# A change to a kernel

A Trainium2 kernel in raw Bass. Each change is traced through the code before it is run; then its result is given, and at the end why.

## The inputs

From the reference program:

~~~python
D_MODEL = 1024
BATCH = 1
SEQ = 512
DEPTH = 2
DEC_BATCH = 8
DEC_SEQ = 4
PAST_LEN = 4096
PAGE_SIZE = 128
HEAD_DIM = 64
GROUP_W = D_MODEL // 4
N_GH = GROUP_W // HEAD_DIM
D_MIX = 4 * GROUP_W
N_MEM = 256
XA_HEADS = 4
XA_HEAD_DIM = D_MODEL // XA_HEADS
D_FF = 4 * D_MODEL
CONV_W = 4
RGLRU_C = 8.0
RW_DECAY_RANK = D_MODEL // 16
RW_A_RANK = D_MODEL // 16
RW_GATE_RANK = D_MODEL // 8
RWKV_W = 3 * GROUP_W + RW_DECAY_RANK + RW_A_RANK + RW_GATE_RANK
MLSTM_W = 4 * GROUP_W + 2 * N_GH
RET_W = 4 * GROUP_W
RGLRU_W = 2 * GROUP_W
N_IN = MLSTM_W + RET_W + RGLRU_W + RWKV_W
CHUNK = 64
ROPE_BASE = 10000.0
ALPHA = (2.0 * DEPTH) ** 0.25
BETA = (8.0 * DEPTH) ** -0.25
LN_EPS = 1e-5
HEAD_EPS = 1e-6
RWKV_GN_EPS = 64e-5
kernel_name = 'hymba_mlstm_retnet_rglru_rwkv7_decoder_step'
F32 = jnp.float32
~~~

The reference program's inputs, by name, type and shape:

~~~text
x_prompt: float32 [1, 512, 1024]
x_sample: float32 [8, 4, 1024]
state_mlstm_C: float32 [2, 8, 4, 64, 64]
state_mlstm_n: float32 [2, 8, 4, 64]
state_mlstm_m: float32 [2, 8, 4]
state_ret: float32 [2, 8, 4, 64, 64]
state_rglru_h: float32 [2, 8, 256]
state_rglru_conv: float32 [2, 8, 3, 256]
state_rwkv_S: float32 [2, 8, 4, 64, 64]
state_rwkv_shift: float32 [2, 8, 1024]
cache_mem_k: float32 [2, 8, 256, 4, 256]
cache_mem_v: float32 [2, 8, 256, 4, 256]
mem_prompt: float32 [1, 256, 1024]
ln_in_g: float32 [1024]
ln_in_b: float32 [1024]
w_in: float32 [2, 1024, 3592]
mlstm_b_i: float32 [2, 4]
mlstm_b_f: float32 [2, 4]
mlstm_g: float32 [2, 256]
ret_g: float32 [2, 256]
conv_w: float32 [2, 4, 256]
conv_b: float32 [2, 256]
rg_w_a: float32 [2, 4, 64, 64]
rg_b_a: float32 [2, 256]
rg_w_x: float32 [2, 4, 64, 64]
rg_b_x: float32 [2, 256]
rg_lam: float32 [2, 256]
rwkv_mu: float32 [2, 1024]
rwkv_w0: float32 [2, 256]
rwkv_w2: float32 [2, 64, 256]
rwkv_a0: float32 [2, 256]
rwkv_a2: float32 [2, 64, 256]
rwkv_g2: float32 [2, 128, 256]
rwkv_k_k: float32 [2, 256]
rwkv_k_a: float32 [2, 256]
rwkv_r_k: float32 [2, 4, 64]
rwkv_lnx_g: float32 [2, 256]
rwkv_lnx_b: float32 [2, 256]
w_out: float32 [2, 1024, 1024]
ln1_g: float32 [2, 1024]
ln1_b: float32 [2, 1024]
xa_wq: float32 [2, 1024, 1024]
xa_wk: float32 [2, 1024, 1024]
xa_wv: float32 [2, 1024, 1024]
xa_wo: float32 [2, 1024, 1024]
ln2_g: float32 [2, 1024]
ln2_b: float32 [2, 1024]
w_up: float32 [2, 1024, 4096]
w_down: float32 [2, 4096, 1024]
ln3_g: float32 [2, 1024]
ln3_b: float32 [2, 1024]
~~~

## The kernel

This version passes the check below. Parts that the changes do not touch are left out, as marked.

~~~python
from contextlib import ExitStack
import concourse.bass as bass
from concourse import mybir
F32 = mybir.dt.float32
ALU = mybir.AluOpType
ACT = mybir.ActivationFunctionType
AX = mybir.AxisListType
P = 128
D = 1024
KC = D // P
DEPTH = 2
SEQ = 512
NB = 8
TS = 4
NS = NB * TS
NT = SEQ + NS
H = 4
HD = 64
FF = 4 * D
FC = FF // P
NMEM = 256
W512 = 512
# ... lines 23 to 27 left out
QSCALE = HD ** -0.5
# ... lines 29 to 37 left out
SLABS_IN = [(2056, 16), (2568, 20), (3080, 24), (0, 0), (512, 4), (1032, 8), (1544, 12)]
# ... lines 39 to 46 left out
def constants():
# ... lines 48 to 74 left out
    ds = np.zeros((P, H, NS))
# ... lines 76 to 79 left out
    hp = 2 * np.arange(2)[None, :] + (p // 64)[:, None]
# ... lines 81 to 94 left out
    sp = np.zeros((P, 2, P))
    sg = np.zeros((P, H, P))
    for h in range(H):
        for pr in range(2):
# ... lines 99 to 115 left out
    table, at, n = [], {}, 0
# ... lines 117 to 131 left out
    def up(self, ins, name, by=1):
        ins.then_inc(self[name], by)
        self.count[name] += by
        return self.count[name]
# ... lines 136 to 140 left out
        self.sig, self.psum = sig, psum
# ... lines 142 to 145 left out
    def begin(self, pe, key, b):
        assert key not in self.turn, key
        if self.uses[b]:
            pe.wait_ge(self.sig[f"free{b}"], self.uses[b])
        self.uses[b] += 1
        self.turn[key] = (b, self.uses[b])
        return self.psum[:, b, :]
    def filled(self, ins, key):
        ins.then_inc(self.sig[f"full{self.turn[key][0]}"], 1)
    def take(self, eng, key):
        b, n = self.turn[key]
        eng.wait_ge(self.sig[f"full{b}"], n)
        return self.psum[:, b, :]
    def give(self, ins, key):
        ins.then_inc(self.sig[f"free{self.turn[key][0]}"], 1)
    def given(self, eng, key):
        b, n = self.turn[key]
        eng.wait_ge(self.sig[f"free{b}"], n)
def build(nc, A, O, table, where):
    with ExitStack() as ctx:
        def sb(name, cols):
            return ctx.enter_context(nc.sbuf_tensor(name, [P, cols], F32))
        con = sb("con", table.shape[1])
        big = sb("big", 32 * NT)
# ... lines 170 to 172 left out
        tmp = sb("tmp", TMP)
        sm = sb("sm", 96)
        psum = ctx.enter_context(nc.psum_tensor("psum", [P, 8, 512], F32))
# ... lines 176 to 181 left out
        def cols(t, at, *shape):
            n = 1
            for s in shape:
                n *= s
            v = t[:, at:at + n]
            if len(shape) == 2:
                v = v.rearrange("p (a b) -> p a b", a=shape[0])
            if len(shape) == 3:
                v = v.rearrange("p (a b c) -> p a b c", a=shape[0], b=shape[1])
            if len(shape) == 4:
                v = v.rearrange("p (a b c d) -> p a b c d", a=shape[0], b=shape[1], c=shape[2])
            return v
# ... lines 194 to 199 left out
        xk = cols(xtok, 0, 5, D)
        wring = cols(ring, 0, 2, KC, W512)
# ... lines 202 to 204 left out
        ident = const("ident")
        lnp = cols(tmp, 0, 2, D)
        yp = O["y_prompt"].rearrange("a (t p) d -> p (a t) d", p=P)
        ys = O["y_sample"].rearrange("b t d -> (b t) d")
# ... lines 209 to 217 left out
        def ln_scalar(s, sig, i, T):
            n = TILES[T][1]
            s.wait_ge(sig["ln_var"], 5 * i + T + 1)
            r = rstd[:n, T:T + 1]
            s.wait_ge(sig["s"], sig.up(s.activation(r, mv[:n, T, 1:2], ACT.Ln, bias=const("eps")[:n, 3:4]), "s"))
            sig.up(s.activation(r, r, ACT.Exp, scale=-0.5), "ln_rstd")
        def ln_pool(g, sig, i, T):
            n = TILES[T][1]
            x = xk[:n, T, :]
            if T == 0:
                g.wait_ge(sig["ln_param"], 32 * (i + 1))
            g.wait_ge(sig["ln_norm"], 5 * i + T + 1)
            g.wait_ge(sig["g"], sig.up(g.tensor_tensor(x, x, lnp[:n, 0, :], ALU.mult), "g"))
            sig.up(g.tensor_tensor(x, x, lnp[:n, 1, :], ALU.add), "ln_done")
        def turn_x_tensor(pe, bk, sig, i, T, banks):
            t0, n = TILES[T]
            pe.wait_ge(sig["ln_done"], 5 * i + T + 1)
# ... lines 235 to 239 left out
        def turn_x_scalar(s, bk, sig, i, T):
            t0, n = TILES[T]
            for g in range(2):
                ps = bk.take(s, ("xT", i, T, g)).rearrange("p (c t) -> p c t", c=4)
                bk.give(s.activation(xTv[:, 4 * g:4 * g + 4, t0:t0 + n], ps[:, :, :n], ACT.Copy), ("xT", i, T, g))
# ... lines 245 to 247 left out
        s0 = Signals(nc, ctx, "in_")
        b0 = Banks(s0, psum)
        with nc.Block() as block:
            @block.tensor
            def _(pe):
                pe.wait_ge(s0["con"], 16)
                for T in range(5):
                    turn_x_tensor(pe, b0, s0, 0, T, (2 * (T % 2), 2 * (T % 2) + 1))
            @block.scalar
            def _(s):
                s.wait_ge(s0["con"], 16)
                for T in range(5):
                    ln_scalar(s, s0, 0, T)
                for T in range(5):
                    turn_x_scalar(s, b0, s0, 0, T)
            @block.vector
            def _(v):
                v.wait_ge(s0["x"], 32)
                for T in range(5):
                    ln_vector(v, s0, 0, T)
            @block.gpsimd
            def _(g):
                for T in range(5):
# ... lines 271 to 284 stand in the diff
        bk = Banks(sig, psum)
        with nc.Fori(0, DEPTH) as l:
            N_ROW_DMAS = len(ROWS) + 2
            N_SMALL_W = 11
            N_OUT1 = []
            def slab_read(sp, n):
                if n < 7:
                    bk.take(sp, ("z", SLABS_IN[n][1] + 3, 1))
                elif n < 9:
                    bk.take(sp, ("wout", 4, n - 7))
                elif n < 13:
                    bk.take(sp, ("kv", n - 9, 1))
                elif n < 15:
                    bk.take(sp, ("q", 4 * (n - 13) + 3, 1))
                elif n < 17:
                    bk.take(sp, ("wo", 4, n - 15))
                elif n < 25:
                    bk.take(sp, ("up", 4 * (n - 17) + 3, 1))
                elif (n - 25) % 4 == 3:
                    bk.take(sp, ("down", (n - 25) // 4, 4))
                else:
                    sp.wait_ge(sig["downread"], n - 25 + 1 - (n - 25) // 4)
            def out_slab(sp, n):
                if n < 9:
                    name, r, c = "w_out", 0, n - 7
                elif n < 13:
                    name, r, c = ("xa_wk", "xa_wv")[(n - 9) // 2], 0, (n - 9) % 2
                elif n < 15:
                    name, r, c = "xa_wq", 0, n - 13
                elif n < 17:
                    name, r, c = "xa_wo", 0, n - 15
                elif n < 25:
                    name, r, c = "w_up", 0, n - 17
                else:
                    name, r, c = "w_down", (n - 25) % 4, (n - 25) // 4
                slab_read(sp, n - 2)
                sp.dma_start(wring[:, n % 2], A[name][bass.ds(l, 1), r * D:(r + 1) * D, c * W512:(c + 1) * W512]
                             .rearrange("a (c p) n -> p (a c) n", p=P)).then_inc(sig[f"slab{n % 2}"], 16)
# ... lines 323 to 342 left out
            lamc = cols(tmp, region("tmp", 6), 3, 2)
# ... lines 344 to 347 left out
            SsT = cols(tmp, region("tmp", 1024), 2, NB, HD)
# ... lines 349 to 409 left out
            def slab_pe(pe, n):
                pe.wait_ge(sig[f"slab{n % 2}"], 16 * (n // 2 + 1))
                return wring[:, n % 2, :, :]
            def after(eng, ins, name):
                eng.wait_ge(sig[name], sig.up(ins, name))
# ... lines 415 to 423 left out
            def x_product(pe, key, bank, lhsT_list):
                product(pe, key, bank, lambda k: xTv[:, k, :], lhsT_list)
# ... lines 426 to 431 left out
            SPARE = [(n, SLABS_IN[n][1] + i, half, k) for n in (4, 5, 6) for i in range(4) for half in range(2) for k in range(KC)]
# ... lines 433 to 436 left out
            def spare_products(pe, point, count, banks):
                at = HALF_DONE.get("at", 0)
                for n, f, half, k in SPARE[at:at + count]:
                    if k == 0 and half == 0 and f == SLABS_IN[n][1]:
                        slab_pe(pe, n)
                    c = HALVES[half][1]
                    if k == 0:
                        bk.begin(pe, ("z", f, half), banks[half])
                    ps = psum[:, bk.turn[("z", f, half)][0], :c.stop - c.start]
                    i = f - SLABS_IN[n][1]
                    ins = pe.matmul(ps, wring[:, n % 2, k, i * P:(i + 1) * P], xTv[:, k, c], start=(k == 0), stop=(k == KC - 1))
                    if k == KC - 1:
                        bk.filled(ins, ("z", f, half))
                HALF_DONE["at"] = min(at + count, len(SPARE))
                HALF_DONE[point] = HALF_DONE["at"] // KC
            def finish_half(pe, point, banks, upto=0):
                at = HALF_DONE["at"]
                spare_products(pe, point, max(-at % KC, KC * upto - at), banks)
# ... lines 455 to 460 stand in the diff
                    ps = bk.begin(pe, ("prow2",), 5)
                    bk.filled(pe.transpose(ps[:, :64], prow2[:64, :], ident[:64, :64]), ("prow2",))
                    pe.wait_ge(sig["Sraw"], 16 * NB)
                    for pr in range(2):
                        ps = bk.begin(pe, ("SsT", pr), 6 + pr).rearrange("p (b c) -> p b c", b=4)
# ... lines 466 to 477 stand in the diff
                    for g in range(2):
                        for f in range(2):
                            product(pe, ("rg", g, f), f, lambda k: X1[:, f, :], [wax[:, g, f, :]])
                    gemm(2)
                    gemm(3)
# ... lines 483 to 490 left out
                    x_product(pe, ("gates",), 0, [wgate[:, k, 0:36] for k in range(KC)])
# ... lines 492 to 503 left out
                    for T in range(5):
# ... lines 505 to 556 left out
                        if T < 4:
# ... lines 558 to 571 left out
                            for cc in range(2):
                                c0 = cc * 64
# ... lines 574 to 783 left out
                def _(v):
# ... lines 785 to 795 left out
                    lam = pc[:, row["rg_lam"]]
                    sig.up(stt(lamc[:, 0, :], lam, -1.0, lam, ALU.mult, ALU.max), "lam")
                    one(ts(lamc[:, 1, :], lam, -1.0, 0.0, ALU.mult, ALU.max))
                    v.wait_ge(sig["lamln"], 1)
# ... lines 800 to 900 left out
                    for T in range(5):
# ... lines 902 to 927 left out
                        if T < 4:
                            bk.given(v, ("UV", T))
                            for cc in range(2):
                                c0, cn = 64 * cc, 2 * T + cc
# ... lines 932 to 1025 left out
                    for pre in ("A", "B"):
# ... lines 1027 to 1035 left out
                        for T in range(5):
# ... lines 1037 to 1091 left out
                            else:
# ... lines 1093 to 1109 left out
                                if pre == "A":
# ... lines 1111 to 1115 left out
                                    sig.up(v.memset(sm[:, 84:85], 0.0), "oc2")
                                bk.given(v, (pre + "nd", T))
                                sig.up(v.memset(sm[:, 85:86], 0.0), pre + "h")
# ... lines 1119 to 1126 left out
                        sig.up(ins, "y" + pre)
                    bk.take(v, ("orow2",))
                    bk.give(v.tensor_copy(orow2[:36, :], psum[:36, 6, :P]), ("orow2",))
# ... lines 1130 to 1141 stand in the diff
                            for half, c in HALVES:
                                z_half(f, half, c)
                    def z_half(f, half, c):
                        fn = ACT.Sigmoid if f in (6, 7) else ACT.Silu if f in (14, 15) else ACT.Copy
                        scale = QSCALE if f in (2, 3, 10, 11) else 1.0
                        ps = bk.take(s, ("z", f, half))
                        bk.give(act(z(f)[:, c], ps[:, 0:c.stop - c.start], fn, scale=scale), ("z", f, half))
                    def spare_tiles(point):
                        while spare_read[0] < HALF_DONE[point]:
                            n, f, half, _ = SPARE[KC * spare_read[0]]
                            z_half(f, half, HALVES[half][1])
                            spare_read[0] += 1
                    spare_read = [0]
# ... lines 1155 to 1160 stand in the diff
                    for g in range(2):
                        for f in range(2):
                            both(("rg", g, f), (X2, X4)[g][:, f, :], ACT.Sigmoid, bias=prm(("rg_b_a", "rg_b_x")[g], f))
                    s.wait_ge(sig["gg3"], 1)
                    sig.up(act(T28, T28, ACT.Sigmoid), "gg4")
                    s.wait_ge(sig["lamc"], 1)
                    for f in range(2):
                        act(X5[:, f, :], X2[:, f, :], ACT.Exp, scale=lamc[:, 2, f:f + 1])
                    for f in range(2):
                        sig.up(act(X2[:, f, :], X2[:, f, :], ACT.Tanh, scale=lamc[:, 1, f:f + 1]), "ga")
                    z_tiles(2)
                    s.wait_ge(sig["t1"], 1)
                    after(s, act(X1, X1, ACT.Ln), "s")
                    sig.up(act(X1, X1, ACT.Exp, scale=0.5), "sq1")
# ... lines 1175 to 1259 left out
                    for q in range(2):
                        for pr in range(2):
                            both(("bcA", q, pr), (X2, X4)[q][:, pr, :], ACT.Copy)
                    for T in range(5):
                        n = TILES[T][1]
                        bk.given(s, ("AG", T))
                        sig.up(act(Em[:n, :, :n], Em[:n, :, :n], ACT.Exp), "AE")
# ... lines 1267 to 1272 left out
                    norm("B", z(ZQ_B, 2), X4, 0)
                @block.gpsimd
                def _(g):
                    def done(ins, name="g"):
                        after(g, ins, name)
# ... lines 1278 to 1283 stand in the diff
                            z_wait(g, 23)
                            g.wait_ge(sig["yC"], 1)
                            g.wait_ge(sig["rows"], 16 * N_ROW_DMAS)
# ... lines 1287 to 1291 left out
                        done(g.tensor_tensor(d[:, :, 1:SEQ], a[:, :, 0:SEQ - 1], a[:, :, 1:SEQ], ALU.subtract))
                        done(g.tensor_scalar(d[:, :, 0:1], a[:, :, 0:1], -1.0, None, ALU.mult))
                        for f in range(4):
                            av, dv = segs(z(20 + 4 * gr + f)), segs(z(28 + f))
                            done(g.tensor_tensor(dv[:, :, 1:TS], av[:, :, 0:TS - 1], av[:, :, 1:TS], ALU.subtract))
# ... lines 1297 to 1325 left out
                    for pre, q0 in (("A", ZQ_A), ("B", ZQ_B)):
                        if pre == "B":
                            g.wait_ge(sig["rot"], 1)
                        for T in range(5):
                            t0, n = TILES[T]
                            if T or pre == "B":
# ... lines 1332 to 1335 left out
                            if pre == "B":
# ... lines 1337 to 1340 left out
                                else:
                                    for a in range(2):
                                        r = slice(a * HD, a * HD + HD)
                                        done(g.tensor_tensor(qspad[r, :, a, :], z(q0, 2)[r, :, SEQ:], const("xi_s", 2, NS)[r], ALU.mult), "Bqs")
                @block.sync
# ... lines 1346 to 1351 stand in the diff
                            a = a.rearrange("a b (f p) -> (a b f) p", p=P)
                        elif name == "conv_w":
# ... lines 1354 to 1356 left out
                        else:
                            a = a.rearrange("a (f p) -> (a f) p", p=P)
# ... lines 1359 to 1376 stand in the diff
                    sp.dma_start(wgate[:, :, 0:4], gsrc[:, :, 0:4]).then_inc(w, 16)
                    sp.dma_start(wgate[:, :, 32:36], gsrc[:, :, 4:8]).then_inc(w, 16)
                    for i, name in enumerate(("rg_w_a", "rg_w_x")):
                        for a in range(2):
                            r = slice(a * HD, a * HD + HD)
                            src = A[name][bass.ds(l, 1)].rearrange("z (q a) i j -> a i (z q) j", a=2)[a]
                            sp.dma_start(wax[r, i, :, r], src).then_inc(w, 16)
                    for i, name in enumerate(("rwkv_w2", "rwkv_a2")):
                        sp.dma_start(wwa[i * 64:i * 64 + 64, 2 * i:2 * i + 2, :].rearrange("p f c -> p (f c)"),
                                     A[name][bass.ds(l, 1)].rearrange("a k n -> (a k) n")).then_inc(w, 16)
                    sp.dma_start(wg2.rearrange("p f c -> p (f c)"), A["rwkv_g2"][bass.ds(l, 1)].rearrange("a k n -> (a k) n")).then_inc(w, 16)
                    sp.dma_start(bif[0:4, 0:1], A["mlstm_b_i"][bass.ds(l, 1)].rearrange("a h -> h a"), allow_slow_non_contiguous=True).then_inc(w, 16)
                    sp.dma_start(bif[32:36, 1:2], A["mlstm_b_f"][bass.ds(l, 1)].rearrange("a h -> h a"), allow_slow_non_contiguous=True).then_inc(w, 16)
                    sp.dma_start(m0[0:4, :], A["state_mlstm_m"][bass.ds(l, 1)].rearrange("a b h -> h (a b)"),
                                 allow_slow_non_contiguous=True).then_inc(sig["m0"], 16)
                    for n in range(2, 7):
                        in_slab(n)
                    def put(name, src, view, waits):
                        waits()
                        sp.dma_start(view(O[name][bass.ds(l, 1)]), src, allow_slow_non_contiguous=name in ("p_m", "s_m")).then_inc(sig["out1"], 16)
# ... lines 1397 to 1404 left out
                    for b in range(NB):
                        sp.dma_start(O["s_S"][bass.ds(l, 1), b].rearrange("a h v k -> v (a h) k"),
                                     Sraw[(b % 2) * HD:(b % 2) * HD + HD, b // 2]).then_inc(sig["Sout"], 16)
                    for a in range(2):
                        sp.dma_start(O["p_S"][bass.ds(l, 1), 0].rearrange("z (q a) v k -> a v (z q) k", a=2)[a],
# ... lines 1410 to 1412 left out
                    for name, dst, sem in (("state_mlstm_C", Cs, "As"), ("state_ret", Rs, "Bs")):
                        for pr in range(2):
                            src = A[name][bass.ds(l, 1), :, 2 * pr:2 * pr + 2].rearrange("a b h k v -> (h k) (a b) v")
                            sp.dma_start(dst[:, pr], src).then_inc(sig[sem], 16)
                    out_slab(sp, 7)
                    sp.wait_ge(sig["mrows"], 1)
                    put("p_m", mcar[0:4, 3:4], lambda o: o.rearrange("a b h -> h (a b)"), lambda: None)
# ... lines 1420 to 1427 stand in the diff
                        for pr in range(2):
                            bk.given(sp, (pre + "sts", pr))
                            put(sn, ss[:, pr], lambda o: o[:, :, 2 * pr:2 * pr + 2].rearrange("a b h k v -> (h k) (a b) v"), lambda: None)
                    bk.given(sp, ("orow2",))
                    put("p_h", orow2[0:2, :], lambda o: o.rearrange("a b (f p) -> (a b f) p", p=P), lambda: None)
# ... lines 1433 to 1439 stand in the diff
            Vp = cols(big, 16 * NT + 2048, 2, D)
            Kr = cols(big, 16 * NT + 4096, 2, 2, D)
            Vr = cols(tmp, 2048, 2, 2, D)
            kpt = cols(tmp, 6144, 2, D)
            KbT = [KpT, cols(tmp, 6144, KC, NMEM)]
            memT = cols(tmp, 8192, KC, NMEM)
# ... lines 1446 to 1449 left out
            pTs = cols(tmp, 8704, 2, P)
            mx = cols(tmp, 10240, 4)
# ... lines 1452 to 1457 stand in the diff
                for T in range(5):
                    t0, n = TILES[T]
                    for half in range(2):
                        ps = bk.begin(pe, (pre, T, half), 2 * (T % 2) + half)
                        for k in range(KC):
                            ins = pe.matmul(ps[:n, :], left[k][:, t0:t0 + n], w[half][:, k, :], start=(k == 0), stop=(k == KC - 1))
                        bk.filled(ins, (pre, T, half))
                    if T >= 2:
                        turn_x_tensor(pe, bk, sig, i, T - 2, (4, 5))
            def residual(v, key, T, half):
                n = TILES[T][1]
                x = xk[:n, T, half * W512:half * W512 + W512]
# ... lines 1470 to 1472 left out
            with nc.Block() as block:
                @block.tensor
                def _(pe):
# ... lines 1476 to 1529 left out
                    for T in range(4):
# ... lines 1531 to 1540 left out
                        for hp in range(2):
                            bk.given(pe, ("pT", T, hp))
                            ps = bk.begin(pe, ("pv", T, hp), hp).rearrange("p (c t) -> p c t", c=4)
                            for c in range(4):
                                h, col = 2 * hp + c // 2, (4 * hp + c) * P
# ... lines 1546 to 1560 left out
                    for b in range(NB):
                        if b < NB - 1:
                            turn_keys(b + 1)
                        for nt in range(2):
                            for g in range(2):
                                bk.given(pe, ("KbT", b, nt, g))
                        for h in range(H):
                            for nt in range(2):
                                for c in range(2):
                                    k = 2 * h + c
                                    ins = pe.matmul(sT_ps[:, nt, h, b, :], KbT[b % 2][:, k, nt * P:(nt + 1) * P],
                                                    qT[:, k, SEQ + TS * b:SEQ + TS * b + TS], start=(c == 0), stop=(c == 1))
# ... lines 1573 to 1578 left out
                    for nt in range(2):
                        ins = pe.transpose(ps[:, nt * P:(nt + 1) * P], sTs[:, nt, :], ident)
                    bk.filled(ins, ("ss",))
                    pe.wait_ge(sig["P"], 5)
                    ps = bk.begin(pe, ("pTs",), 4)
# ... lines 1584 to 1604 stand in the diff
                @block.vector
                def _(v):
                    v.wait_ge(sig["xres"], 32)
                    for T in range(5):
                        for half in range(2):
                            residual(v, ("wout", T, half), T, half)
                        ln_vector(v, sig, 0, T)
                    for T in range(4):
                        for hp in range(2):
                            ps = bk.take(v, ("s", T, hp)).rearrange("p (a n) -> p a n", a=2)
                            if T and hp == 0:
                                v.wait_ge(sig["P"], T)
                            sig.up(v.tensor_reduce(mx[:, 2 * hp:2 * hp + 2], ps, AX.X, ALU.max, negate=True), "max")
                        v.wait_ge(sig["exp"], H * (T + 1))
                        after(v, v.reciprocal(inv, sums), "v")
                        sig.up(v.tensor_tensor(Pm, Pm, inv.unsqueeze(2).broadcast_to([P, H, NMEM]), ALU.mult), "P")
                        for hp in range(2):
                            ps = bk.take(v, ("pT", T, hp))
                            bk.give(v.tensor_copy(pT[:, 2 * hp:2 * hp + 2].rearrange("p a n t -> p (a n t)"), ps), ("pT", T, hp))
                    for b in range(NB):
                        if b >= 2:
                            v.wait_ge(sig["KbTread"], b - 1)
                        for g in range(2):
                            ps = bk.take(v, ("KbT", b, 0, g)).rearrange("p (c t) -> p c t", c=4)
                            bk.give(v.tensor_copy(KbT[b % 2][:, 4 * g:4 * g + 4, 0:P], ps), ("KbT", b, 0, g))
                    ps = bk.take(v, ("sT",))
                    bk.give(v.tensor_copy(sTs.rearrange("p n t -> p (n t)"), ps[:, 0:256]), ("sT",))
                    ps = bk.take(v, ("ss",))
                    sig.up(v.tensor_reduce(mx[:, 0:1], ps[:, 0:256], AX.X, ALU.max, negate=True), "max")
# ... lines 1634 to 1641 stand in the diff
                        ln_vector(v, sig, 1, T)
# ... lines 1643 to 1654 stand in the diff
                            bk.give(act(memT[:, 4 * g:4 * g + 4, nt * P:(nt + 1) * P], ps, ACT.Copy), ("memT", nt, g))
                    for s_ in range(4):
                        dst = kpt if s_ < 2 else Vp
                        for nt in range(2):
                            ps = bk.take(s, ("kv", s_, nt))
                            bk.give(act(dst[:, nt, (s_ % 2) * W512:(s_ % 2) * W512 + W512], ps, ACT.Copy), ("kv", s_, nt))
                        if s_ < 2:
                            turn_x_scalar(s, bk, sig, 0, 3 + s_)
                        if s_ == 2:
                            for nt in range(2):
                                for g in range(2):
                                    ps = bk.take(s, ("KpT", nt, g)).rearrange("p (c t) -> p c t", c=4)
                                    bk.give(act(KpT[:, 4 * g:4 * g + 4, nt * P:(nt + 1) * P], ps, ACT.Copy), ("KpT", nt, g))
                    for f in range(KC):
                        for part, c in HALVES:
                            ps = bk.take(s, ("q", f, part))
                            bk.give(act(qT[:, f, c], ps[:, 0:c.stop - c.start], ACT.Copy, scale=XSCALE), ("q", f, part))
                    for T in range(4):
# ... lines 1673 to 1676 left out
                        for hp in range(2):
                            s.wait_ge(sig["max"], 2 * T + hp + 1)
                            ps = bk.take(s, ("s", T, hp)).rearrange("p (a n) -> p a n", a=2)
                            for a in range(2):
                                h = 2 * hp + a
                                ins = act(Pm[:, h, :], ps[:, a, :], ACT.Exp, bias=mx[:, h:h + 1], accum_out=sums[:, h:h + 1])
                                if a == 0:
                                    sig.up(ins, "exp")
                            bk.give(ins, ("s", T, hp))
                            bk.given(s, ("s", T, hp))
                            sig.up(s.copy(sm[:, 86:87], const("eps")[:, 0:1]), "exp")
                        for hp in range(2):
                            ps = bk.take(s, ("pv", T, hp)).rearrange("p (c t) -> p c t", c=4)
                            bk.give(act(aT[:, 4 * hp:4 * hp + 4, t0:t0 + n], ps, ACT.Copy), ("pv", T, hp))
                    for b in range(NB):
                        if b >= 2:
                            s.wait_ge(sig["KbTread"], b - 1)
                        for g in range(2):
                            ps = bk.take(s, ("KbT", b, 1, g)).rearrange("p (c t) -> p c t", c=4)
                            bk.give(act(KbT[b % 2][:, 4 * g:4 * g + 4, P:2 * P], ps, ACT.Copy), ("KbT", b, 1, g))
                    s.wait_ge(sig["max"], 9)
                    ps = bk.take(s, ("ss",))
# ... lines 1699 to 1722 stand in the diff
                    out_slab(sp, 10)
                    def kv_load(name, dst, b, s_):
                        sp.dma_start(dst[:, b % 2], A[name][bass.ds(l, 1), b].rearrange("a (t p) h d -> p (a t) (h d)", p=P)).then_inc(sig[f"{s_}{b % 2}"], 16)
                    kv_load("cache_mem_v", Vr, 0, "V")
                    kv_load("cache_mem_v", Vr, 1, "V")
                    out_slab(sp, 11)
                    out_slab(sp, 12)
# ... lines 1730 to 1734 left out
                    sp.wait_ge(sig["ln_done"], 5)
                    ln_params(sp, sig, A["ln2_g"][bass.ds(l, 1)].rearrange("a n -> (a n)"), A["ln2_b"][bass.ds(l, 1)].rearrange("a n -> (a n)"))
                    for nt in range(2):
                        bk.given(sp, ("kv", 1, nt))
                    sp.dma_start(O["p_mem_k"][bass.ds(l, 1)].rearrange("a b (t p) h d -> p (a b t) (h d)", p=P), kpt).then_inc(sig["memout"], 16)
                    out_slab(sp, 13)
# ... lines 1741 to 1743 left out
                    sp.dma_start(O["p_mem_v"][bass.ds(l, 1)].rearrange("a b (t p) h d -> p (a b t) (h d)", p=P), Vp).then_inc(sig["memout"], 16)
# ... lines 1745 to 1758 left out
            with nc.Block() as block:
                @block.tensor
                def _(pe):
                    for g in range(2):
                        bk.given(pe, ("xT", 1, 4, g))
                    for n in range(8):
                        w = slab_pe(pe, 17 + n)
                        for i in range(4):
                            f = 4 * n + i
                            x_product(pe, ("up", f), f % 2, [w[:, k, i * P:(i + 1) * P] for k in range(KC)])
                    for half in range(2):
                        for ks in range(4):
                            w = slab_pe(pe, 25 + 4 * half + ks)
                            if half == 0:
                                pe.wait_ge(sig["h"], 8 * (ks + 1))
                            for T in range(5):
                                t0, n = TILES[T]
                                key = ("down", half, T)
                                if ks == 0:
                                    bk.begin(pe, key, T if half == 0 else (5 + T) % 8)
                                ps = psum[:, bk.turn[key][0], :]
                                for k in range(KC):
                                    ins = pe.matmul(ps[:n, :], hT[:, ks * KC + k, t0:t0 + n], w[:, k, :],
                                                    start=(ks == 0 and k == 0), stop=(ks == 3 and k == KC - 1))
                                if ks == 3:
                                    bk.filled(ins, key)
                                    if half == 1 and T >= 2:
                                        turn_x_tensor(pe, bk, sig, 2, T - 2, (2, 3))
                                elif T == 4:
                                    sig.up(ins, "downread")
                    turn_x_tensor(pe, bk, sig, 2, 3, (2, 3))
                    turn_x_tensor(pe, bk, sig, 2, 4, (2, 3))
                @block.vector
                def _(v):
                    for T in range(5):
                        residual(v, ("down", 0, T), T, 0)
                    for T in range(5):
                        residual(v, ("down", 1, T), T, 1)
                        ln_vector(v, sig, 2, T)
                @block.scalar
                def _(s):
                    for f in range(FC):
                        for part, c in HALVES:
                            ps = bk.take(s, ("up", f, part))
# ... lines 1803 to 1814 stand in the diff
                    for T in range(5):
                        ln_pool(g, sig, 2, T)
                @block.sync
                def _(sp):
# ... lines 1819 to 1829 stand in the diff
         ("p_S", (DEPTH, 1, H, HD, HD)), ("p_shift", (DEPTH, 1, D)),
         ("p_mem_k", (DEPTH, 1, NMEM, H, 256)), ("p_mem_v", (DEPTH, 1, NMEM, H, 256)),
# ... lines 1832 to 1834 left out
def kernel(**inputs):
# ... lines 1836 to 1839 left out
    arrays, ins, outs = {}, {}, {}
# ... lines 1841 to 1843 left out
        ins[name] = nc.dram_tensor("in_" + name, a.shape, F32, kind="ExternalInput").ap()
    table, where = constants()
    arrays["in_table"] = table
# ... lines 1847 to 1852 left out
~~~

## The check

Each version is built for the chip and then run in the instruction-level simulator with its race detector on. The run must end, and the outputs must be finite and agree with the reference within bounds. A version can fail by a data race, a semaphore race, a deadlock, NaN or inf, wrong values, a read of memory that it has not written, or a refusal by the build. The simulator fills memory that was never written with NaN and refuses most reads of bytes that still belong to an earlier tile.

## Change 1, to the kernel above

~~~diff
--- before.py
+++ after.py
@@ -271,14 +271,10 @@
                     ln_pool(g, s0, 0, T)
             @block.sync
             def _(sp):
-                sp.dma_start(con[:, :], table).then_inc(s0["con"], 16)
                 sp.dma_start(xk[:, 0:4, :], A["x_prompt"].rearrange("a (t p) d -> p (a t) d", p=P)).then_inc(s0["x"], 16)
                 sp.dma_start(xk[:NS, 4, :], A["x_sample"].rearrange("b t d -> (b t) d")).then_inc(s0["x"], 16)
                 ln_params(sp, s0, A["ln_in_g"], A["ln_in_b"])
-                sp.wait_ge(s0["ln_done"], 5)
-                sp.dma_start(yp, xk[:, 0:4, :]).then_inc(s0["y"], 16)
-                sp.dma_start(ys, xk[:NS, 4, :]).then_inc(s0["y"], 16)
-                sp.wait_ge(s0["y"], 32)
+                sp.dma_start(con[:, :], table).then_inc(s0["con"], 16)
         engines = list(nc.engines.keys())
         nc.multi_engine_barrier(engines, sems_to_clear=s0.numbers())
         sig = Signals(nc, ctx, "")
@@ -455,6 +451,12 @@
             with nc.Block() as block:
                 @block.tensor
                 def _(pe):
+                    def gemm(n):
+                        c0, f0 = SLABS_IN[n]
+                        w = slab_pe(pe, n)
+                        for i in range(4):
+                            x_product(pe, ("z", f0 + i), (f0 + i) % 2, [w[:, k, i * P:(i + 1) * P] for k in range(KC)])
+                    gemm(0)
                     pe.wait_ge(sig["rows"], 16 * N_ROW_DMAS)
                     ps = bk.begin(pe, ("prow",), 4)
                     bk.filled(pe.transpose(ps[:, :N_ROWS], prow[:N_ROWS, :], ident[:N_ROWS, :N_ROWS]), ("prow",))
@@ -466,12 +468,6 @@
                         for b4 in range(4):
                             ins = pe.transpose(ps[:, b4, :], Sraw[:, b4, 2 * pr:2 * pr + 2, :].rearrange("p a b -> p (a b)"), ident)
                         bk.filled(ins, ("SsT", pr))
-                    def gemm(n):
-                        c0, f0 = SLABS_IN[n]
-                        w = slab_pe(pe, n)
-                        for i in range(4):
-                            x_product(pe, ("z", f0 + i), (f0 + i) % 2, [w[:, k, i * P:(i + 1) * P] for k in range(KC)])
-                    gemm(0)
                     gemm(1)
                     pe.wait_ge(sig["small_w"], 16 * N_SMALL_W)
                     pe.wait_ge(sig["xc"], 1)
@@ -1130,12 +1126,10 @@
                 @block.scalar
                 def _(s):
                     act = s.activation
-                    for pr in range(2):
-                        ps = bk.take(s, ("SsT", pr))
-                        bk.give(act(SsT[:, pr].rearrange("p b v -> p (b v)"), ps, ACT.Copy), ("SsT", pr))
-                    s.wait_ge(sig["lam"], 1)
-                    after(s, act(lamc[:, 0, :], lamc[:, 0, :], ACT.Exp, scale=-1.0), "s")
-                    sig.up(act(lamc[:, 0, :], lamc[:, 0, :], ACT.Ln, bias=1.0), "lamln")
+                    def lam_decay():
+                        s.wait_ge(sig["lam"], 1)
+                        after(s, act(lamc[:, 0, :], lamc[:, 0, :], ACT.Exp, scale=-1.0), "s")
+                        sig.up(act(lamc[:, 0, :], lamc[:, 0, :], ACT.Ln, bias=1.0), "lamln")
                     def z_tiles(n):
                         f0 = SLABS_IN[n][1]
                         for f in range(f0, f0 + 4):
@@ -1155,6 +1149,10 @@
                     def both(key, dst, fn, **kw_):
                         drain(s, key, lambda ps, c: act(dst[:, c], ps, fn, **kw_))
                     z_tiles(0)
+                    for pr in range(2):
+                        ps = bk.take(s, ("SsT", pr))
+                        bk.give(act(SsT[:, pr].rearrange("p b v -> p (b v)"), ps, ACT.Copy), ("SsT", pr))
+                    lam_decay()
                     z_wait(s, 19)
                     sig.up(act(T28, z(ZG_C, 2), ACT.Square), "gg2")
                     z_tiles(1)
@@ -1278,6 +1276,7 @@
                     done(g.memset(wgate, 0.0))
                     done(g.memset(wax, 0.0))
                     done(g.memset(wwa, 0.0), "wzero")
+                    g.wait_ge(sig["y"], 32)
                     done(g.memset(dpad, 0.0))
                     for gr in range(2):
                         if gr == 0:
@@ -1346,6 +1345,17 @@
                 def _(sp):
                     def lay(name):
                         return A[name][bass.ds(l, 1)]
+                    def slab(n, src):
+                        if n >= 2:
+                            slab_read(sp, n - 2)
+                        sp.dma_start(wring[:, n % 2], src).then_inc(sig[f"slab{n % 2}"], 16)
+                    def in_slab(n):
+                        c0 = SLABS_IN[n][0]
+                        slab(n, A["w_in"][bass.ds(l, 1), :, c0:c0 + W512].rearrange("a (c p) n -> p (a c) n", p=P))
+                    in_slab(0)
+                    in_slab(1)
+                    sp.dma_start(yp, xk[:, 0:4, :]).then_inc(sig["y"], 16)
+                    sp.dma_start(ys, xk[:NS, 4, :]).then_inc(sig["y"], 16)
                     for name, (r0, k) in ROWS.items():
                         a = lay(name)
                         if name == "state_rwkv_shift" or name == "state_rglru_h":
@@ -1359,18 +1369,10 @@
                         sp.dma_start(prow[r0:r0 + k, :], a).then_inc(sig["rows"], 16)
                     sp.dma_start(prow2[0:48, :], lay("state_rglru_conv").rearrange("a b i (f p) -> (a b i f) p", p=P)).then_inc(sig["rows"], 16)
                     sp.dma_start(prow2[48:64, :], lay("state_mlstm_n").rearrange("a b (q h) d -> (a b q) (h d)", h=2)).then_inc(sig["rows"], 16)
+                    sp.wait_ge(sig["y"], 32)
                     for b in range(NB):
                         src = A["state_rwkv_S"][bass.ds(l, 1), b].rearrange("a h v k -> v (a h) k")
                         sp.dma_start(Sraw[(b % 2) * HD:(b % 2) * HD + HD, b // 2], src).then_inc(sig["Sraw"], 16)
-                    def slab(n, src):
-                        if n >= 2:
-                            slab_read(sp, n - 2)
-                        sp.dma_start(wring[:, n % 2], src).then_inc(sig[f"slab{n % 2}"], 16)
-                    def in_slab(n):
-                        c0 = SLABS_IN[n][0]
-                        slab(n, A["w_in"][bass.ds(l, 1), :, c0:c0 + W512].rearrange("a (c p) n -> p (a c) n", p=P))
-                    in_slab(0)
-                    in_slab(1)
                     sp.wait_ge(sig["wzero"], 1)
                     w = sig["small_w"]
                     gsrc = A["w_in"][bass.ds(l, 1), :, GATE_COL:GATE_COL + 8].rearrange("a (c p) n -> p (a c) n", p=P)
@@ -1420,8 +1422,6 @@
                     put("s_m", m0[0:4, :], lambda o: o.rearrange("a b h -> h (a b)"), lambda: None)
                     for pre, st, ss, pn, sn in (("A", Cb, Cs, "p_C", "s_C"), ("B", Rb, Rs, "p_R", "s_R")):
                         sp.wait_ge(sig[pre + "state"], 4)
-                        if pre == "B":
-                            out_slab(sp, 8)
                         for a in range(2):
                             r = slice(a * HD, a * HD + HD)
                             put(pn, st[r, :, r], lambda o: o[:, 0].rearrange("z (q a) k v -> a k (z q) v", a=2)[a], lambda: None)
@@ -1433,7 +1433,6 @@
                     put("s_h", orow2[2:18, :], lambda o: o.rearrange("a b (f p) -> (a b f) p", p=P), lambda: None)
                     put("p_n", orow2[18:20, :], lambda o: o.rearrange("a b (q h) d -> (a b q) (h d)", h=2), lambda: None)
                     put("s_n", orow2[20:36, :], lambda o: o.rearrange("a b (q h) d -> (a b q) (h d)", h=2), lambda: None)
-                    sp.wait_ge(sig["out1"], 16 * len(N_OUT1))
             qT = z(0, 8)
             aT = z(8, 8)
             KpT = cols(big, 16 * NT, KC, NMEM)
@@ -1452,6 +1451,8 @@
             sums = cols(tmp, 10244, 4)
             inv = cols(tmp, 10248, 4)
             mems = Kr[:, 0]
+            pOwn = cols(big, 16 * NT, NB, 2, P)
+            pvs = cols(tmp, 10260, 2, W512)
             Y = [z(f) for f in (6, 7, 14, 15, 18, 19, 20, 21)]
             def project_tensor(pe, pre, left, slabs, i):
                 w = [slab_pe(pe, n) for n in slabs]
@@ -1584,21 +1585,29 @@
                     for nt in range(2):
                         ins = pe.transpose(ps[:, nt * P:(nt + 1) * P], Ps[:, nt * P:(nt + 1) * P], ident)
                     bk.filled(ins, ("pTs",))
-                    bk.given(pe, ("pTs",))
-                    ps = bk.begin(pe, ("pvs",), 5)[:, 0:256].rearrange("p (c b t) -> p c b t", c=KC, b=NB)
+                    for half in range(2):
+                        bk.begin(pe, ("pvs", half), 5 + half)
                     for b in range(NB):
                         pe.wait_ge(sig[f"V{b % 2}"], 16 * (b // 2 + 1))
-                        for c in range(KC):
+                        pe.wait_ge(sig["pOwn"], b + 1)
+                        for half in range(2):
                             for nt in range(2):
-                                col = (c // 2) * NS + TS * b
-                                ins = pe.matmul(ps[:, c, b, :], Vr[:, b % 2, nt, c * P:(c + 1) * P], pTs[:, nt, col:col + TS],
-                                                start=(nt == 0), stop=(nt == 1))
+                                ins = pe.matmul(psum[:, 5 + half, :], pOwn[:, b, nt, :], Vr[:, b % 2, nt, half * W512:half * W512 + W512],
+                                                start=(b == 0 and nt == 0), stop=(b == NB - 1 and nt == 1))
+                            if b == NB - 1:
+                                bk.filled(ins, ("pvs", half))
                         if b < NB - 1:
                             sig.up(ins, "Vread")
-                    bk.filled(ins, ("pvs",))
                     for hp in range(2):
                         bk.given(pe, ("pv", 3, hp))
-                    bk.given(pe, ("pvs",))
+                    for half in range(2):
+                        bk.given(pe, ("pvs", half))
+                        ps = bk.begin(pe, ("pvT", half), 5 + half).rearrange("p (c t) -> p c t", c=4)
+                        for c in range(4):
+                            ins = pe.transpose(ps[:, c, :], pvs[:, half, c * P:(c + 1) * P], ident)
+                        bk.filled(ins, ("pvT", half))
+                    for half in range(2):
+                        bk.given(pe, ("pvT", half))
                     project_tensor(pe, "wo", [aT[:, c, :] for c in range(KC)], (15, 16), 1)
                     turn_x_tensor(pe, bk, sig, 1, 3, (4, 5))
                     turn_x_tensor(pe, bk, sig, 1, 4, (4, 5))
@@ -1634,8 +1643,16 @@
                     v.wait_ge(sig["exp"], 17)
                     after(v, v.reciprocal(inv[:, 0:1], sums[:, 0:1]), "v")
                     sig.up(v.tensor_scalar(Ps, Ps, inv[:, 0:1], None, ALU.mult), "P")
+                    v.wait_ge(sig["pOwn0"], 1)
                     ps = bk.take(v, ("pTs",))
-                    bk.give(v.tensor_copy(pTs.rearrange("p n t -> p (n t)"), ps[:, 0:256]), ("pTs",))
+                    pT_ps = ps[:, 0:256].rearrange("p (n h b t) -> p n h b t", n=2, h=H, b=NB)
+                    for b in range(NB):
+                        ins = v.tensor_copy(pOwn[:, b].rearrange("p n (h b t) -> p n h b t", h=H, b=NB)[:, :, :, b, :], pT_ps[:, :, :, b, :])
+                        if b < NB - 1:
+                            sig.up(ins, "pOwn")
+                    bk.give(ins, ("pTs",))
+                    bk.given(v, ("pTs",))
+                    sig.up(v.memset(sm[:, 80:81], 0.0), "pOwn")
                     for T in range(5):
                         for half in range(2):
                             residual(v, ("wo", T, half), T, half)
@@ -1643,12 +1660,10 @@
                 @block.scalar
                 def _(s):
                     act = s.activation
-                    for T in range(3):
+                    for T in range(5):
                         ln_scalar(s, sig, 0, T)
-                    for T in (3, 4):
-                        ln_scalar(s, sig, 0, T)
-                        turn_x_scalar(s, bk, sig, 0, T - 3)
-                    turn_x_scalar(s, bk, sig, 0, 2)
+                        if T >= 2:
+                            turn_x_scalar(s, bk, sig, 0, T - 2)
                     for nt in range(2):
                         for g in range(2):
                             ps = bk.take(s, ("memT", nt, g)).rearrange("p (c t) -> p c t", c=4)
@@ -1699,24 +1714,39 @@
                     bk.give(act(Ps, ps[:, 0:256], ACT.Exp, bias=mx[:, 0:1], accum_out=sums[:, 0:1]), ("ss",))
                     bk.given(s, ("ss",))
                     sig.up(s.copy(sm[:, 86:87], const("eps")[:, 0:1]), "exp")
-                    ps = bk.take(s, ("pvs",))[:, 0:256].rearrange("p (c t) -> p c t", c=KC)
-                    bk.give(act(aT[:, :, SEQ:], ps, ACT.Copy), ("pvs",))
-                    for T in range(3):
+                    for half in range(2):
+                        ps = bk.take(s, ("pvs", half))
+                        bk.give(act(pvs[:, half, :], ps, ACT.Copy), ("pvs", half))
+                    for half in range(2):
+                        ps = bk.take(s, ("pvT", half)).rearrange("p (c h t) -> p c h t", c=4, h=H)
+                        for a in range(2):
+                            h = 2 * half + a
+                            ins = act(aT[:, 2 * h:2 * h + 2, SEQ:], ps[:, 2 * a:2 * a + 2, h, :], ACT.Copy)
+                        bk.give(ins, ("pvT", half))
+                    for T in range(5):
                         ln_scalar(s, sig, 1, T)
+                        if T >= 2:
+                            turn_x_scalar(s, bk, sig, 1, T - 2)
                     for T in (3, 4):
-                        ln_scalar(s, sig, 1, T)
-                        turn_x_scalar(s, bk, sig, 1, T - 3)
-                    for T in (2, 3, 4):
                         turn_x_scalar(s, bk, sig, 1, T)
                 @block.gpsimd
                 def _(g):
-                    for i in range(2):
-                        for T in range(5):
-                            ln_pool(g, sig, i, T)
+                    for T in range(5):
+                        ln_pool(g, sig, 0, T)
+                    for nt in range(2):
+                        bk.given(g, ("KpT", 1, nt))
+                    for hp in range(2):
+                        bk.take(g, ("s", 3, hp))
+                    after(g, g.memset(pOwn, 0.0), "g")
+                    sig.up(g.memset(sm[:, 79:80], 0.0), "pOwn0")
+                    for T in range(5):
+                        ln_pool(g, sig, 1, T)
                 @block.sync
                 def _(sp):
                     sp.dma_start(xk[:, 0:4, :], yp).then_inc(sig["xres"], 16)
                     sp.dma_start(xk[:NS, 4, :], ys).then_inc(sig["xres"], 16)
+                    out_slab(sp, 8)
+                    sp.wait_ge(sig["out1"], 16 * len(N_OUT1))
                     ln_params(sp, sig, A["ln1_g"][bass.ds(l, 1)].rearrange("a n -> (a n)"), A["ln1_b"][bass.ds(l, 1)].rearrange("a n -> (a n)"))
                     sp.dma_start(mems, A["mem_prompt"].rearrange("a (t p) d -> p (a t) d", p=P)).then_inc(sig["mem"], 16)
                     out_slab(sp, 9)
@@ -1803,12 +1833,11 @@
                             bk.give(s.activation(hT[:, f, c], ps[:, 0:c.stop - c.start], ACT.Relu), ("up", f, part))
                             bk.given(s, ("up", f, part))
                         sig.up(s.activation(hT[:, f, :], hT[:, f, :], ACT.Square), "h")
-                    for T in range(3):
+                    for T in range(5):
                         ln_scalar(s, sig, 2, T)
+                        if T >= 2:
+                            turn_x_scalar(s, bk, sig, 2, T - 2)
                     for T in (3, 4):
-                        ln_scalar(s, sig, 2, T)
-                        turn_x_scalar(s, bk, sig, 2, T - 3)
-                    for T in (2, 3, 4):
                         turn_x_scalar(s, bk, sig, 2, T)
                 @block.gpsimd
                 def _(g):
@@ -1819,11 +1848,13 @@
                     ln_params(sp, sig, A["ln3_g"][bass.ds(l, 1)].rearrange("a n -> (a n)"), A["ln3_b"][bass.ds(l, 1)].rearrange("a n -> (a n)"))
                     for n in range(19, 33):
                         out_slab(sp, n)
-                    sp.wait_ge(sig["ln_done"], 15)
-                    sp.dma_start(yp, xk[:, 0:4, :]).then_inc(sig["y"], 16)
-                    sp.dma_start(ys, xk[:NS, 4, :]).then_inc(sig["y"], 16)
-                    sp.wait_ge(sig["y"], 32)
             nc.multi_engine_barrier(engines, sems_to_clear=sig.numbers())
+        with nc.Block() as block:
+            @block.sync
+            def _(sp):
+                sp.dma_start(yp, xk[:, 0:4, :]).then_inc(s0["out"], 16)
+                sp.dma_start(ys, xk[:NS, 4, :]).then_inc(s0["out"], 16)
+                sp.wait_ge(s0["out"], 32)
 _OUTS = [("y_prompt", (1, SEQ, D)), ("y_sample", (NB, TS, D)),
          ("p_C", (DEPTH, 1, H, HD, HD)), ("p_n", (DEPTH, 1, H, HD)), ("p_m", (DEPTH, 1, H)),
          ("p_R", (DEPTH, 1, H, HD, HD)), ("p_h", (DEPTH, 1, 256)), ("p_conv", (DEPTH, 1, 3, 256)),
~~~

### Trace

1. The diff in order.
- Prologue sync: the `con` load moves last; the y store and its wait go.
- Block 1 PE: `gemm(0)` moves ahead of the `prow`, `prow2` and `SsT` transposes (banks 4 to 7).
- Block 1 scalar: `z_tiles(0)` now precedes the `SsT` drains and `lam_decay()`.
- Block 1 gpsimd: `g.wait_ge(sig["y"], 32)` before the `dpad` memset.
- Block 1 sync: slabs 0 and 1 come first, then stores of `xk` on `y`, and a wait for 32 before the `Sraw` loads. `out_slab(sp, 8)` and the `out1` wait move to block 2.
- New views: `pOwn` on `big` at 16*NT, `pvs` on `tmp` at 10260.
- Block 2 PE: `pvs` becomes accumulation over samples in banks 5 and 6, then four transposes per bank under key `pvT`.
- Block 2 vector: eight copies into `pOwn`, semaphores `pOwn0` and `pOwn`.
- Block 2 scalar: merged LN loops; `pvs` and `pvT` drains.
- Block 2 gpsimd: a memset of `pOwn` between the two LN passes.
- Block 2 sync: `xres` loads, slab 8, then the `out1` wait.
- Block 3: merged LN loops; y stores removed. A final block stores `xk` on `s0["out"]`.

2. Prologue. `ln_scalar` reads `const("eps")`, and scalar and PE each open with `wait_ge(s0["con"], 16)`. The vector waits for `x` at 32, and the pool waits for `ln_param` in `ln_pool`. Issuing `con` last delays readers without exposing them. The removed `ln_done` wait at 5 guarded only the removed stores; PE still waits for `ln_done` up to 5 at T = 4. This part closes.

3. Can block 1 deadlock after the reorder? Scalar blocks on `take` of `("z", 16, ...)`, filled by `gemm(0)`, which needs slab 0 and `xTv`. Slab 0 is now sync's first DMA and n = 0 skips `slab_read`. PE then reaches `prow`, the vector raises `lam`, and scalar answers `lamln` after the `SsT` drains. The vector's `v.wait_ge(sig["lamln"], 1)` waits on scalar, which at that point waits only on PE and `lam`. The printed lines form no cycle.

4. Are the `xk` stores of block 1 safe? The next writers that carry a new wait are the `Sraw` loads (sync, `y` at 32) and `dpad` (gpsimd, `y` at 32). The placement of the other regions is in left-out lines, so whether another buffer shares `xtok` cannot be read here. The last writer of `xk` is `ln_pool` with T = 4; PE's `turn_x_tensor` waits for `ln_done` at 5 or 15 before the block ends, and a barrier follows. That leg is ordered.

5. The moved `out1` wait. Block 2 starts with `xres` into `xk` while the stores on `out1` may be in flight. Sources such as `Cs`, `Rs` and `orow2` have left-out placements, so no verdict can rest on this.

6. Now the new buffer: what else lives at 16*NT in `big`? NT = 544, so the start is column 8704. `pOwn = cols(big, 16 * NT, NB, 2, P)` has 8*2*128 = 2048 columns, 8704 to 10752. `KpT = cols(big, 16 * NT, KC, NMEM)` has 8*256 = 2048 columns, exactly the same range. `Vp` begins at 10752 and is untouched.

7. When is `KpT` dead? Gpsimd assumes the prompt scores are its last reader: it waits `bk.given(g, ("KpT", 1, nt))` for the writes and `bk.take(g, ("s", 3, hp))` for PE's last prompt score products. Then comes `g.memset(pOwn, 0.0)`. But an unchanged line says `KbT = [KpT, cols(tmp, 6144, KC, NMEM)]`. So `KbT[0]` is the same 2048 columns, used by samples b = 0, 2, 4 and 6.

8. Trips of the sample loop.
- b = 0: the vector writes `KbT[0][:, 4g:4g+4, 0:P]` after `take(("KbT", 0, 0, g))`; scalar writes the `P:2*P` halves after its own take. PE then reads `KbT[0]` in the `sT_ps` products.
- b = 1 uses the `tmp` half.
- b = 2: the writers wait for `KbTread` at 1 and write `KbT[0]` again.
- b = 6: they wait for `KbTread` at 5, and PE reads `KbT[0]` for the last time.
All these accesses follow the T loop in vector and scalar order, so they come after the full signals of `("s", 3, hp)` as well.

9. Does anything order the memset against these? The only signal after the memset is `pOwn0`. Its only printed waiter is the vector, `v.wait_ge(sig["pOwn0"], 1)`, placed after the `ss` maximum and reciprocal, long after the vector's copies for b = 7. Scalar's b = 0 copies wait for PSUM fills, and PE's products wait for `given` of the `KbT` banks; neither waits for gpsimd. In the other direction, the memset's waits stop at the third prompt score. It does not wait for `KbTread`, `sT` or `ss`. The memset and the vector's first write to `KbT[0]` are therefore unordered both ways. The Trainium skill says the engines run independently and synchronize only through semaphores, and calls unsynced concurrent access to the same memory a real hazard.

10. Could another chain save it? Gpsimd's preceding `ln_pool` pass for i = 0 ends earlier, and its next pass (i = 1) follows the memset. No product for b = 0 needs `ln_done` from i = 1. There is no chain.

11. What if the memset always ran early? The `KbT[0]` copies for b = 0, 2, 4, 6 would cover the zeros with keys. `pOwn[:, b, nt, :]` then carries foreign columns for b' other than b into the sums of `pvs`, where every one of 128 rows (h, b', t) accumulates over all b. The values would be wrong. If it ran in the middle, it would zero keys under PE. Only a memset after b = 6 gives right values, and no wait enforces that.

12. The remaining pieces. `pOwn` is raised 7 times by copies b = 0..6, and the eighth by `memset(sm[:, 80:81])` after `given(("pTs",))`; PE waits for `b + 1` up to 8, so the counts agree. `start` on b = 0, nt = 0 occurs once per bank 5 and 6, with 512 fp32 columns, one bank each. The transposes in `pvT` wait for `given(("pvs", half))`. Per head, columns `2 * a:2 * a + 2` and `h` pick [2, 32] against `aT[:, 2h:2h+2, SEQ:]`, 32 wide. These agree. The size of `tmp` beyond 11284 is not printed.

13. Block 3 and the end: PE's last `turn_x_tensor` waits for `ln_done` at 15 before the barrier, so the final stores read finished `xk`.

14. Weighing: the unordered overlap of `g.memset(pOwn, 0.0)` with the vector and scalar writes and PE reads of `KbT[0]` holds on every schedule as a missing order, and it is met in layer 0 before any output is compared. Wrong values would be the second symptom. The forecast is a data race on `big` columns 8704 to 10752.

Verdict before the run: it fails with a data race (chance of passing: 5 in 100).

### Result

The version failed with a data race.

~~~text
RaceCondition: Single-core race (core 0)
WRITE(big) without proper synchronization with prior op WRITE(big) which is Pool instruction #118, but this WRITE is only synchronized with Pool instructions through #117.
Prior Instruction I-5682 :  PL Memset wait:S[full5]>=27 out=[dt.float32@big_set+8704:[[17408, 128], [1, 2048]]] mode=Const constant=0  update:S[g]++1
Current Instruction I-5269 : DVE TensorCopy wait:S[full4]>=58 out=[dt.float32@big_set+8704:[[17408, 128], [256, 4], [1, 128]]] in=[dt.float32@psum_set+2048:[[4096, 128], [1, 512]]]  update:S[free4]++1
~~~

## Trying a fix

Step 9 already found this fault. The Pool memset of 2048 columns at 8704 waits only for full5 >= 27, while the DVE copy into KbT[0], waiting for full4 >= 58, does not count it. The repair must put the memset after the b = 6 products; the full signal of ("sT",) does this.

~~~diff
--- before.py
+++ after.py
@@ -1736,6 +1736,5 @@
                     for nt in range(2):
                         bk.given(g, ("KpT", 1, nt))
-                    for hp in range(2):
-                        bk.take(g, ("s", 3, hp))
+                    bk.take(g, ("sT",))
                     after(g, g.memset(pOwn, 0.0), "g")
                     sig.up(g.memset(sm[:, 79:80], 0.0), "pOwn0")
~~~

The vector takes ("sT",) to copy all sample scores, so its signal follows every product; PE waited for each KbT drain before those products. All uses of KbT[0] then precede the memset, and pOwn0 orders the copies after it. No printed wait before the sT fill needs the later pool work, so no cycle appears. The left-out fill line, left-out placements and the newly reached pvT path and second layer remain the risk. Chance of passing: 83 in 100.

The patched version passed the check.

The run confirms that the order now holds in the simulator; the patched version was not run on a chip. The patch cures the fault. It gives up the overlap of the memset with the sample score products, those of b = 7 included, which read the `tmp` half. That the left-out fill of `("sT",)` follows every product is inferred. "The repair must put the memset after the b = 6 products" holds only while `pOwn` stays on the columns of `KbT[0]`. "waits only for full5 >= 27" is false: the printed lines also wait for both `("KpT", 1, nt)` and `("s", 3, 0)`.

## Why change 1 failed

The deciding rule is the one that the Trainium skill states in its big picture of the architecture: the engines are independent processors, and only semaphores order them. Before the change the pool wrote nothing in this part of `big` during block 2. `KbT[0]` passed only between vector, scalar and PE, ordered by `given` on the `KbT` banks and by `KbTread`. A chip would be harmed: an early memset leaves keys in the zeros, and a midway one wipes keys that PE reads.

The trace in hindsight. The forecast was right. Steps 6 to 9 decided it: the same columns, the `KbT` alias and no chain from the memset to the key copies.

Step 9 is false in two places. "The only signal after the memset is `pOwn0`": the memset itself raises `g`, as the message shows, and the following `ln_pool` pass raises `ln_done`; neither is waited on by the key copies. "stop at the third prompt score": `("s", 3, hp)` is T = 3, the fourth and last prompt tile.

Steps 4 and 5 stayed open on left-out placements; the patched version keeps those lines and passes, which settles them for the simulator only. Step 12's `tmp` size doubt is settled likewise. The run showed no second fault. The wrong values of step 11 were not run.

To carry over. When a new buffer is laid over an old one, list every alias of the old view, here `KbT[0]` for `KpT`, and check that the first write is ordered, directly or through other waits, after the last use under any of those names.
